# Strided attention over 16 shared keys per head, with softmax

A Trainium2 kernel in Tile, and a series of changes to it. Each change is traced through the code, then its result is given.

The 96 heads are handled as 24 groups of four, and `Program` records each step as an op on one engine with the names it reads and writes. `plan` turns those names into semaphore waits and tracks what each engine already knows of the others. DVE transposes bf16 queries into `qt`, PE forms scores in `sc_ps`, DVE and ACT do the maximum, exponential and sums, POOL scales into `wt`, PE transposes and multiplies by `v_all`, and ACT evicts `o_ps` to `out_sb` for the stores. The PE steps after setup run in a loop of 13 turns of two groups, which waits only on the counted gates `turned`, `weighted`, `free0` and `free1` and subtracts 2 from each per turn. Gated ops increment their gate and not their engine's own semaphore.

## The reference

~~~python
import numpy as np
def setup_inputs():
    batch, heads, seq, dim = (8, 12, 1024, 64)
    return {'Q': np.random.randn(batch, heads, seq, dim).astype(np.float32), 'K': np.random.randn(batch, heads, seq, dim).astype(np.float32), 'V': np.random.randn(batch, heads, seq, dim).astype(np.float32), 'stride': 64}
def reference(Q: np.ndarray, K: np.ndarray, V: np.ndarray, stride: int) -> np.ndarray:
    batch, heads, seq, dim = Q.shape
    scale = 1.0 / np.sqrt(dim)
    result = np.zeros_like(V)
    for i in range(seq):
        attend_positions = np.arange(0, seq, stride)
        q = Q[:, :, i:i + 1, :].copy()
        k = K[:, :, attend_positions, :].copy()
        v = V[:, :, attend_positions, :].copy()
        scores = np.einsum('bhqd,bhkd->bhqk', q, k) * scale
        weights = np.exp(scores - np.max(scores, axis=-1, keepdims=True))
        weights = weights / (np.sum(weights, axis=-1, keepdims=True) + 1e-10)
        result[:, :, i, :] = np.einsum('bhqk,bhkd->bhqd', weights, v)[:, :, 0, :]
    return result.astype(np.float32)
import numpy as _np_drawn
_drawn = setup_inputs
def setup_inputs():
    _np_drawn.random.seed(228257001)
    return _drawn()
~~~

## The kernel

This version passes the check below.

~~~python
import dataclasses
import math
from contextlib import ExitStack
import concourse.bass as bass
import concourse.tile as tile
from concourse import bass_utils, mybir
from concourse._compat import with_exitstack
FP32 = mybir.dt.float32
BF16 = mybir.dt.bfloat16
I16 = mybir.dt.int16
I32 = mybir.dt.int32
AF = mybir.ActivationFunctionType
ALU = mybir.AluOpType
def _ap_with(ap: bass.AP, new_ap, extra_offset: int = 0) -> bass.AP:
    return dataclasses.replace(
        ap, ap=[list(p) for p in new_ap], offset=ap.offset + extra_offset
    )
def _copy(nc, out: bass.AP, in_: bass.AP):
    sides = [
        mybir.BassSymbolicTensorAccessPattern(
            ap=side.ap, dtype=side.dtype, bass_ap=side,
            is_dma=True, for_custom_bir_dma=True,
        )
        for side in (in_, out)
    ]
    return nc.sync.add_instruction(
        mybir.InstDMACopy(
            name=nc.get_next_instruction_name(), engine=mybir.EngineType.SP,
            ins=sides[:1], outs=sides[1:], queue="qSPDynamicHW",
            mode="Copy",
        )
    )
class Program:
    ENGINES = ("PE", "DVE", "ACT", "POOL", "SP")
    def __init__(self, nc, tc):
        self.nc, self.tc, self.ops = nc, tc, []
        self.writer, self.readers = {}, {}
    def op(self, engine, fn, reads=(), writes=(), after=(), lane=None, gate=None, gates=(), times=1, looped=False, last=False):
        i = len(self.ops)
        deps, own = set(after), set()
        for k in reads:
            deps.add(self.writer.get(k))
            own.add(self.writer.get(k))
        for k in writes:
            deps.update(self.readers.get(k, ()))
            deps.add(self.writer.get(k))
            own.add(self.writer.get(k))
        deps.discard(None)
        for k in reads:
            self.readers.setdefault(k, []).append(i)
        for k in writes:
            self.writer[k], self.readers[k] = i, []
        self.ops.append(dict(
            engine=engine, fn=fn, lane=lane or engine, deps=deps, own=own,
            gate=gate, gates=gates, times=times, last=last, looped=looped,
        ))
        return i
    def plan(self):
        known = {e: {} for e in self.ENGINES}
        before = {e: {} for e in self.ENGINES}
        signals = set()
        carriers = {}
        for i, o in enumerate(self.ops):
            if o["gate"]:
                carriers.setdefault(o["gate"], []).extend([i] * o["times"])
        def learn(e, d):
            for k, v in self.ops[d]["done"].items():
                known[e][k] = max(known[e].get(k, -1), v)
        for i, o in enumerate(self.ops):
            e, waits, gate_waits = o["engine"], [], list(o["gates"])
            for gate, n in o["gates"]:
                assert carriers[gate][n - 1] < i, (i, gate, n)
                learn(e, carriers[gate][n - 1])
            for d in sorted(o["deps"], reverse=True):
                p = self.ops[d]
                if p["lane"] == e and (e == "PE" or d not in o["own"]):
                    continue
                if known[e].get(p["lane"], -1) >= d:
                    continue
                assert not o["looped"], ("needs more gates", i, e, d, p["lane"])
                while d is not None and self.ops[d]["gate"]:
                    later = (j for j in range(d + 1, i) if self.ops[j]["lane"] == p["lane"])
                    d = next(later, None)
                if d is None:
                    raise AssertionError(("nothing behind the gate", i, e, p["gate"]))
                else:
                    waits.append(d)
                learn(e, d)
            o["waits"], o["gates"] = waits, gate_waits
            signals.update(waits)
            done = dict(known[e])
            if o["lane"] == e:
                for k, v in before[e].items():
                    done[k] = max(done.get(k, -1), v)
                before[e] = done
            done[o["lane"]] = i
            o["done"] = done
        counts = {}
        for i, o in enumerate(self.ops):
            transfer = o["lane"] != o["engine"]
            o["step"] = 16 if transfer else int(i in signals or o["engine"] == "PE" or o["last"])
            if o["gate"]:
                assert not transfer and i not in signals, (i, o)
                o["step"] = 0
            assert o["step"] or o["gate"] or not o["looped"], (i, o)
            if o["step"]:
                counts[o["lane"]] = counts.get(o["lane"], 0) + o["step"]
            o["count"] = counts.get(o["lane"], 0)
        return counts, list(carriers)
    def emit(self, loop):
        nc = self.nc
        engines = {
            "PE": nc.tensor, "DVE": nc.vector, "ACT": nc.scalar,
            "POOL": nc.gpsimd, "SP": nc.sync,
        }
        counts, names = self.plan()
        sems = {lane: nc.alloc_semaphore(f"at_{lane}") for lane in counts}
        gates = {name: nc.alloc_semaphore(f"gate_{name}") for name in names}
        with self.tc.tile_critical(no_gpsimd_drain=True):
            for e in ("ACT", "DVE", "POOL"):
                engines[e].addr_align(128, max_nops=0)
            begun = False
            for o in self.ops:
                if o["looped"]:
                    if not begun:
                        loop(sems, gates)
                        begun = True
                    continue
                for gate, n in o["gates"]:
                    assert o["engine"] == "PE" and not begun
                    engines[o["engine"]].wait_ge(gates[gate], n)
                for d in o["waits"]:
                    p = self.ops[d]
                    engines[o["engine"]].wait_ge(sems[p["lane"]], p["count"])
                r = o["fn"]()
                if o["gate"]:
                    r.then_inc(gates[o["gate"]], o["times"])
                elif o["step"]:
                    r.then_inc(sems[o["lane"]], o["step"])
            nc.sync.wait_ge(sems["ACT"], counts["ACT"])
        stores = [(sems[lane], n) for lane, n in counts.items() if lane.startswith("out")]
        return stores, [*sems.values(), *gates.values()]
@with_exitstack
def kernel_body(
    ctx: ExitStack,
    tc: tile.TileContext,
    Q: bass.AP,
    K: bass.AP,
    V: bass.AP,
    stride: int,
    out: bass.AP,
):
    nc = tc.nc
    B, H, S, D = Q.shape
    NK = S // stride
    scale = 1.0 / math.sqrt(D)
    P = 128
    HG = 4
    NG = B * H // HG
    NC = NG // 2
    SD = S * D
    TURN = 2
    assert B * H == NG * HG and S == 1024 and D == 64 and NK == 16 and NG % TURN == 0
    QBUFS = 11
    OBUFS = 8
    RUN = 2
    sb = ctx.enter_context(tc.tile_pool(name="sb", bufs=1))
    ps = ctx.enter_context(tc.tile_pool(name="ps", bufs=1, space=bass.MemoryType.PSUM))
    edge = sb.tile([P, 32], FP32, name="edge")
    qn = [sb.tile([P, 32 * D], FP32, name=f"qn{i}") for i in range(QBUFS)]
    out_all = [sb.tile([P, RUN, 2, 16, D], FP32, name=f"out_sb{i}") for i in range(OBUFS // RUN)]
    out_sb = [out_all[i // RUN][:, i % RUN] for i in range(OBUFS)]
    k_raw = sb.tile([P, NC, D], FP32, name="k_raw")
    v_raw = sb.tile([P, NC, D], FP32, name="v_raw")
    qb = [sb.tile([P, 32 * D], BF16, name=f"qb{i}") for i in range(2)]
    qt = [sb.tile([P, 32 * D], BF16, name=f"qt{i}") for i in range(2)]
    k_bf = sb.tile([P, NC, D], BF16, name="k_bf")
    k_r = sb.tile([P, NC, D], BF16, name="k_r")
    v_bf = sb.tile([P, NC, D], BF16, name="v_bf")
    v_rep = sb.tile([P, NC, 2, D], BF16, name="v_rep")
    identity = sb.tile([P, P], BF16, name="identity")
    perm_v = sb.tile([P, 2, 2, 2, 2, NK], BF16, name="perm_v")
    s_sel = sb.tile([P, 4], BF16, name="s_sel")
    mask = sb.tile([P, 4, D], BF16, name="mask")
    k_t = sb.tile([P, NG + 4, 2, 4 * NK], BF16, name="k_t")
    v_all = [sb.tile([P, 4, D], BF16, name=f"v_all{i}") for i in range(2)]
    top = [sb.tile([P, 32], FP32, name=f"top{i}") for i in range(2)]
    low = sb.tile([P, 32, NK], FP32, name="low")
    ex = [sb.tile([P, 32, NK], FP32, name=f"ex{i}") for i in range(2)]
    total = [sb.tile([P, 32], FP32, name=f"total{i}") for i in range(2)]
    rec = [sb.tile([P, 32], FP32, name=f"rec{i}") for i in range(2)]
    wt = [sb.tile([P, 32, NK], BF16, name=f"wt{i}") for i in range(2)]
    wb_all = sb.tile([P, 2, 8, P], BF16, name="wb_all")
    wb = [wb_all[:, i] for i in range(2)]
    sc_ps = [ps.tile([P, 512], FP32, name=f"sc{i}") for i in range(2)]
    tp_ps = [ps.tile([P, 8, D], BF16, name=f"tp{i}") for i in range(2)]
    o_ps = ps.tile([P, 4, 512], FP32, name="o")
    prog = Program(nc, tc)
    op = prog.op
    stored = {}
    def load(g):
        n = 32
        op("SP", lambda: _copy(
            nc, qn[g % QBUFS],
            _ap_with(Q, [[HG * SD // n, n], [1, HG * SD // n]], g * HG * SD),
        ), writes=[f"qn{g % QBUFS}{h}" for h in range(2)], lane=f"q{g % QBUFS}")
    kv_src = [[stride * D, P], [2 * HG * SD, NC], [1, D]]
    def load_rows(name, tile_, src, lane):
        op("SP", lambda: nc.sync.dma_start(tile_, _ap_with(src, kv_src)),
           writes=[name], lane=lane)
    load_rows("k_raw", k_raw, K, f"out{OBUFS - 2}")
    load(0)
    load_rows("v_raw", v_raw, V, f"out{OBUFS - 1}")
    for g in range(1, QBUFS):
        load(g)
    op("POOL", lambda: nc.gpsimd.memset(identity, 0.0), writes=["identity"])
    op("POOL", lambda: nc.gpsimd.affine_select(
        out=identity, in_=identity, compare_op=ALU.not_equal, fill=1.0, base=0,
        pattern=[[-1, P]], channel_multiplier=1,
    ), reads=["identity"], writes=["identity"])
    id_v = identity.rearrange("p (c b a k) -> p c b a k", c=2, b=2, a=2)
    for c in range(2):
        for a in range(2):
            op("POOL", lambda c=c, a=a: nc.gpsimd.tensor_copy(
                out=perm_v[:, c, a],
                in_=id_v[:, c, :, a].unsqueeze(1).to_broadcast([P, 2, 2, NK]),
            ), reads=["identity"], writes=[f"perm{c}{a}"])
    op("POOL", lambda: nc.gpsimd.memset(k_t, 0.0),
       writes=[f"k_t{c}{s}" for c in range(2) for s in range(4)])
    op("POOL", lambda: nc.gpsimd.memset(v_all[1], 0.0), writes=["v1"])
    op("DVE", lambda: nc.vector.tensor_reduce(
        out=s_sel, in_=identity.rearrange("p (h s k) -> p s h k", h=2, s=4),
        op=ALU.max, axis=mybir.AxisListType.XY,
    ), reads=["identity"], writes=["s_sel"])
    op("POOL", lambda: nc.gpsimd.tensor_copy(
        out=mask, in_=s_sel.unsqueeze(2).to_broadcast([P, 4, D])
    ), reads=["s_sel"], writes=["mask"])
    op("POOL", lambda: nc.gpsimd.memset(wb_all, 0.0),
       writes=[f"wb{i}{a}" for i in range(2) for a in range(2)])
    def key_rows():
        op("ACT", lambda: nc.scalar.copy(k_bf, k_raw), reads=["k_raw"], writes=["k_bf"])
        op("DVE", lambda: nc.vector.transpose(
            k_r.rearrange("p n d -> p (n d)").bitcast(I32),
            k_bf.rearrange("p n d -> p (n d)").bitcast(I32),
        ), reads=["k_bf"], writes=["k_r"])
    def keys(c, h, engine):
        src, dst = 32 * (2 * c + h // 2), 32 * h
        col = 32 * (h % 2) + NK * (h // 2)
        fn = {"DVE": nc.vector.tensor_copy, "ACT": nc.scalar.copy}[engine]
        op(engine, lambda: fn(
            k_t[dst : dst + 32, c : NG : 2, :, col : col + NK],
            k_r[src : src + 32].rearrange(
                "p n (a k f) -> p a n f k", a=2, f=2
            )[:, h % 2],
        ), reads=["k_r"], writes=[f"k_t{c}{h}"])
    def value_rows(n):
        rows = o_ps[:, 2 * n : 2 * n + 2, 0 : NC // 2 * D].rearrange("p c (n d) -> p c n d", d=D)
        def products():
            for c in range(2):
                r = nc.tensor.matmul(
                    rows[:, c], lhsT=perm_v[:, c].rearrange("p a i b k -> p (a i b k)"),
                    rhs=v_bf[:, 6 * n : 6 * n + 6], start=True, stop=True,
                )
            return r
        op("PE", products, reads=["v_bf"] + [f"perm{c}{a}" for c in range(2) for a in range(2)],
           writes=[f"o{n}"])
        op("ACT", lambda: nc.scalar.copy(
            v_rep[:, 6 * n : 6 * n + 6].rearrange("p n c d -> p c n d"), rows
        ), reads=[f"o{n}"], writes=[f"v_rep{n}"])
    def values(g):
        op("POOL", lambda: nc.gpsimd.tensor_tensor(
            out=v_all[g % 2], in0=mask,
            in1=v_rep[:, g // 2, g % 2].unsqueeze(1).to_broadcast([P, 4, D]), op=ALU.mult,
        ), reads=["mask", f"v_rep{g // 12}"], writes=[f"v{g % 2}"])
    half = 16 * D
    def cast(g, shared):
        q, b = qn[g % QBUFS], qb[g % 2]
        if shared:
            op("ACT", lambda: nc.scalar.copy(b[:, half:], q[:, half:]),
               reads=[f"qn{g % QBUFS}1"], writes=[f"qb{g % 2}1"])
            op("POOL", lambda: nc.gpsimd.tensor_copy(out=b[:, 0:half], in_=q[:, 0:half]),
               reads=[f"qn{g % QBUFS}0"], writes=[f"qb{g % 2}0"])
        else:
            op("POOL", lambda: nc.gpsimd.tensor_copy(out=b, in_=q),
               reads=[f"qn{g % QBUFS}{h}" for h in range(2)],
               writes=[f"qb{g % 2}{h}" for h in range(2)])
    def transpose(g):
        k_in = {0: "0", 1: "1"}.get(g)
        words = qt[g % 2].bitcast(I32)
        if g >= NG:
            op("DVE", lambda: nc.vector.memset(qt[g % 2][:, 0:2], 0.0), reads=["low"], writes=[f"qt{g % 2}"],
               gate="turned")
            return
        op("DVE", lambda: nc.vector.transpose(
            _ap_with(words, [words.ap[0], [1, 2], [D, 16], [2, 32]]), qb[g % 2].bitcast(I32),
        ), reads=[f"qb{g % 2}0", f"qb{g % 2}1"] + [f"k_t{k_in}{h}" for h in range(4) if k_in],
           writes=[f"qt{g % 2}"], gate="turned")
    def score_products(g, k):
        for i in range(8):
            for f in range(2):
                r = nc.tensor.matmul(
                    _ap_with(
                        sc_ps[g % 2], [sc_ps[g % 2].ap[0], [64, 2], [1, 32]],
                        extra_offset=128 * (i // 2) + 32 * (i % 2),
                    ),
                    lhsT=_ap_with(qt[g % 2], [qt[g % 2].ap[0], [2, P]], extra_offset=2 * P * i + f),
                    rhs=k_t[:, k, f], start=f == 0, stop=f == 1,
                )
        return r
    def scores(g, looped):
        op("PE", None if looped else lambda: score_products(g, g),
           reads=[f"qt{g % 2}"] + [f"k_t{g % 2}{h}" for h in range(4)],
           writes=[f"sc{g % 2}"], gates=[("turned", g + 1)], looped=looped)
    def largest(g):
        s = sc_ps[g % 2].rearrange("p (t k) -> p t k", k=NK)
        m = top[g % 2]
        op("DVE", lambda: nc.vector.tensor_reduce(
            out=m, in_=s, op=ALU.max, axis=mybir.AxisListType.X,
        ), reads=[f"sc{g % 2}"], writes=[f"top{g % 2}"])
        op("DVE", lambda: nc.vector.tensor_tensor(
            out=low, in0=s, in1=m.unsqueeze(2).to_broadcast([P, 32, NK]), op=ALU.subtract,
        ), reads=[f"sc{g % 2}", f"top{g % 2}"], writes=["low"])
    def raise_(g):
        op("ACT", lambda: nc.scalar.activation(
            out=ex[g % 2], in_=low, func=AF.Exp, bias=0.0, scale=scale,
        ), reads=["low"], writes=[f"ex{g % 2}"])
    def sums(g):
        op("DVE", lambda: nc.vector.tensor_reduce(
            out=total[g % 2], in_=ex[g % 2], op=ALU.add, axis=mybir.AxisListType.X,
        ), reads=[f"ex{g % 2}"], writes=[f"total{g % 2}"])
        op("DVE", lambda: nc.vector.reciprocal(rec[g % 2], total[g % 2]),
           reads=[f"total{g % 2}"], writes=[f"rec{g % 2}"])
    def weights(g):
        if g >= NG:
            op("POOL", lambda: nc.gpsimd.memset(wt[g % 2][:, 0:1, 0:2], 0.0), writes=[f"wt{g % 2}"], gate="weighted")
            return
        op("POOL", lambda: nc.gpsimd.tensor_tensor(
            out=wt[g % 2], in0=ex[g % 2],
            in1=rec[g % 2].unsqueeze(2).to_broadcast([P, 32, NK]), op=ALU.mult,
        ), reads=[f"ex{g % 2}", f"rec{g % 2}"], writes=[f"wt{g % 2}"], gate="weighted")
    def turn_products(g):
        for c in range(4):
            r = nc.tensor.transpose(
                tp_ps[g % 2][:, 2 * c : 2 * c + 2].rearrange("p a b -> p (a b)"),
                wt[g % 2][:, 8 * c : 8 * c + 8].rearrange("p t k -> p (t k)"), identity,
            )
        return r
    def turn(g, looped):
        op("PE", None if looped else lambda: turn_products(g),
           reads=[f"wt{g % 2}", "identity"], writes=[f"tp{g % 2}{a}" for a in range(2)], gates=[("weighted", g + 1)], looped=looped)
    def spread(g):
        for a in range(2):
            rows = slice(64 * a, 64 * a + 64)
            op("ACT", lambda rows=rows: nc.scalar.copy(wb[g % 2][rows, :, rows], tp_ps[g % 2][rows]),
               reads=[f"tp{g % 2}{a}"], writes=[f"wb{g % 2}{a}"])
    def output_products(g, n):
        for c in range(2 * n, 2 * n + 2):
            for u in range(2):
                r = nc.tensor.matmul(
                    _ap_with(
                        o_ps, [o_ps.ap[0], [128, 2], [256, 2], [1, D]],
                        extra_offset=512 * c + D * u,
                    ),
                    lhsT=wb[g % 2][:, 2 * c + u],
                    rhs=v_all[g % 2].rearrange("p s d -> p (s d)"), start=True, stop=True,
                )
        return r
    def outputs(g, n):
        op("PE", None, reads=[f"wb{g % 2}0", f"wb{g % 2}1", f"v{g % 2}"], writes=[f"o{n}"],
           gates=[(f"free{n}", g + 2)], looped=True)
    def evict(g, n):
        to = out_sb[g % OBUFS].rearrange("p b (c x) d -> p c b (x d)", c=4)
        half = slice(2 * n, 2 * n + 2)
        plain = g >= NG - 1 - 2 * n
        ready = [f"wb{(g + 1) % 2}0", f"wb{(g + 1) % 2}1"] * (n == 0)
        op("ACT", lambda: nc.scalar.copy(
            to[:, half], o_ps[:, half].rearrange("p c (b x) -> p c b x", b=2)
        ), reads=[f"o{n}"] + ready, writes=[f"out{g % OBUFS}.{n}"],
           after=[stored[g - OBUFS]] if g >= OBUFS and not n else [],
           gate=None if plain else f"free{n}", last=g == NG - 1 and n == 1)
        if plain:
            free([f"out{g % OBUFS}.{n}"], n)
    def free(reads, n):
        op("ACT", lambda: nc.scalar.nop(), reads=reads, gate=f"free{n}")
    def send(g, n):
        o = out_sb[g % OBUFS]
        return _copy(
            nc,
            _ap_with(out, [[16 * D, P], [2 * SD, 2 * n], [1, 16 * D]], g * HG * SD),
            _ap_with(o, [o.ap[0], [1, 1], [1, 32 * n * D]]),
        )
    def store(g, n):
        both = range(g, g + n)
        sent = op("SP", lambda: send(g, n), lane=f"out{g % OBUFS}",
                  reads=[f"out{i % OBUFS}.{n}" for i in both for n in range(2)])
        stored.update((i, sent) for i in both)
    key_rows()
    for h in range(4):
        keys(0, h, "ACT")
    cast(0, True)
    transpose(0)
    for h in range(4):
        keys(1, h, "ACT")
    scores(0, False)
    cast(1, True)
    largest(0)
    raise_(0)
    transpose(1)
    scores(1, False)
    op("ACT", lambda: nc.scalar.copy(v_bf, v_raw), reads=["v_raw"], writes=["v_bf"])
    cast(2, True)
    sums(0)
    weights(0)
    value_rows(0)
    values(0)
    value_rows(1)
    for n in range(2):
        free([f"v_rep{n}"], n)
    early = dict(
        cast=(0, 1, 2), transpose=(0, 1), scores=(0, 1), largest=(0,), raise_=(0,), sums=(0,),
        weights=(0,), values=(0,),
    )
    DEPTH = 4
    turns = (NG + 2) // TURN
    ahead = 1
    def queue(g):
        for n in range(g + QBUFS + ahead if g else QBUFS, g + QBUFS + ahead + 1):
            if n < NG:
                load(n)
        first = g - g % RUN
        if g == NG - 2:
            store(g, 1)
        elif g == NG - 3 or g % RUN == RUN - 1 and g < NG - 1:
            store(first, g - first + 1)
    def at(i, stage, lag):
        g = i - lag
        if g in early.get(stage, ()):
            return
        if stage == "transpose" and 0 <= g < NG + 4:
            transpose(g)
        elif stage == "scores" and 0 <= g < NG + 4:
            scores(g, True)
        elif stage == "weights" and 0 <= g < NG + 2:
            weights(g)
        elif stage == "turn" and 0 <= g < NG + 2:
            turn(g, True)
        elif stage in ("outA", "outB") and -1 <= g < NG + 1:
            outputs(g, int(stage == "outB"))
        elif stage == "spread" and 0 <= g < NG:
            spread(g)
        elif stage in ("evA", "evB") and g == -1:
            n = int(stage == "evB")
            free([f"o{n}"] + ["wb00", "wb01"] * (1 - n), n)
        elif stage in ("evA", "evB") and 0 <= g < NG:
            evict(g, int(stage == "evB"))
        elif stage == "cast" and 0 <= g < NG:
            cast(g, False)
        elif 0 <= g < NG and stage in stages:
            stages[stage](g)
    stages = dict(sums=sums, largest=largest, raise_=raise_, queue=queue, values=values)
    ORDER = "transpose0 cast-1 turn3 spread3 sums2 outA4 largest1 evA4 outB4 evB4 values3 scores0 weights2 raise_1 queue4".split()
    for i in range(1, NG + 5):
        for step in ORDER:
            name = step.rstrip("-0123456789")
            at(i, name, int(step[len(name):]))
    def pe_stream(sems, gates):
        pe = nc.tensor
        done = sems["PE"]
        with pe.Fori(0, turns) as turn_:
            for j in range(TURN):
                pe.wait_ge(gates["turned"], j + 3)
                score_products(j, turn_ * TURN + (j + 2)).then_inc(done, 1)
                pe.wait_ge(gates["weighted"], j + 1)
                turn_products(j).then_inc(done, 1)
                for n in range(2):
                    pe.wait_ge(gates[f"free{n}"], j + 1)
                    output_products(j + 1, n).then_inc(done, 1)
            for name in ("turned", "weighted", "free0", "free1"):
                pe.sem_inc(gates[name], -TURN)
    pending, sems = prog.emit(pe_stream)
    with tc.tile_critical(sync_engine=mybir.EngineType.Pool, no_gpsimd_drain=True) as landed:
        for sem, n in pending:
            nc.gpsimd.wait_ge(sem, n)
        nc.clear_and_free_semaphores(sems)
    tc.no_sync_barrier()
    end = send(NG - 1, 1)
    tc.declare_no_dep(end.ins, landed, reason="waits for the older stores alone")
_INS = ['Q', 'K', 'V', 'stride']
_OUTS = [((8, 12, 1024, 64), 'float32')]
_NUMBERS = {'stride': 64}
def kernel(**inputs):
    import numpy as _np
    import concourse.bacc as _bacc
    import concourse.tile as _tile
    from concourse import mybir as _mybir
    from concourse.bass_utils import run_bass_kernel_spmd as _run
    nc = _bacc.Bacc("TRN2", target_bir_lowering=False, num_devices=1)
    arrays, args = {}, []
    for name in _INS:
        if name in _NUMBERS:
            args.append(_NUMBERS[name])
            continue
        a = _np.ascontiguousarray(inputs[name])
        if a.dtype.kind in "iu":
            a = a.astype(_np.int64)
        arrays[f"in_{name}_dram"] = a
        args.append(nc.dram_tensor(f"in_{name}_dram", a.shape, _mybir.dt.from_np(a.dtype), kind="ExternalInput").ap())
    for i, (shape, dtype) in enumerate(_OUTS):
        dt = _mybir.dt.from_np(_np.dtype(dtype))
        args.append(nc.dram_tensor(f"out_{i}_dram", shape, dt, kind="ExternalOutput").ap())
    with _tile.TileContext(nc) as tc:
        kernel_body(tc, *args)
    r = _run(nc, [arrays], core_ids=[0])
    got = tuple(r.results[0][f"out_{i}_dram"] for i in range(len(_OUTS)))
    return got[0]
~~~

## The check

Each version is built for the chip and then run in the instruction-level simulator with its race detector on. The run must end, and the outputs must be finite and agree with the reference within bounds. A version can fail by a data race (a PSUM bank conflict among them), a semaphore race, a deadlock, NaN or inf, wrong values, a read of memory that it has not written, or a refusal by the build. The simulator fills memory that was never written with NaN and refuses most reads of bytes that still belong to an earlier tile. Tile gives a tile its slot at its first write; tiles of one tag take their slots in the order in which the code first writes them, while other ready work may be reordered; a deadlock over slots is found when the kernel is built.

## Change 1, to the kernel above

~~~diff
--- before.py
+++ after.py
@@ -225,7 +225,7 @@
                 out=perm_v[:, c, a],
                 in_=id_v[:, c, :, a].unsqueeze(1).to_broadcast([P, 2, 2, NK]),
             ), reads=["identity"], writes=[f"perm{c}{a}"])
-    op("POOL", lambda: nc.gpsimd.memset(k_t, 0.0),
+    op("DVE", lambda: nc.vector.memset(k_t, 0.0),
        writes=[f"k_t{c}{s}" for c in range(2) for s in range(4)])
     op("POOL", lambda: nc.gpsimd.memset(v_all[1], 0.0), writes=["v1"])
     op("DVE", lambda: nc.vector.tensor_reduce(
@@ -235,7 +235,7 @@
     op("POOL", lambda: nc.gpsimd.tensor_copy(
         out=mask, in_=s_sel.unsqueeze(2).to_broadcast([P, 4, D])
     ), reads=["s_sel"], writes=["mask"])
-    op("POOL", lambda: nc.gpsimd.memset(wb_all, 0.0),
+    op("DVE", lambda: nc.vector.memset(wb_all, 0.0),
        writes=[f"wb{i}{a}" for i in range(2) for a in range(2)])
     def key_rows():
         op("ACT", lambda: nc.scalar.copy(k_bf, k_raw), reads=["k_raw"], writes=["k_bf"])
@@ -288,8 +288,8 @@
         k_in = {0: "0", 1: "1"}.get(g)
         words = qt[g % 2].bitcast(I32)
         if g >= NG:
-            op("DVE", lambda: nc.vector.memset(qt[g % 2][:, 0:2], 0.0), reads=["low"], writes=[f"qt{g % 2}"],
-               gate="turned")
+            op("DVE", lambda: nc.vector.nop(), reads=["low"], gate="turned",
+               times=1 if g == NG else 3)
             return
         op("DVE", lambda: nc.vector.transpose(
             _ap_with(words, [words.ap[0], [1, 2], [D, 16], [2, 32]]), qb[g % 2].bitcast(I32),
@@ -332,7 +332,7 @@
            reads=[f"total{g % 2}"], writes=[f"rec{g % 2}"])
     def weights(g):
         if g >= NG:
-            op("POOL", lambda: nc.gpsimd.memset(wt[g % 2][:, 0:1, 0:2], 0.0), writes=[f"wt{g % 2}"], gate="weighted")
+            op("POOL", lambda: nc.gpsimd.nop(), gate="weighted", times=2)
             return
         op("POOL", lambda: nc.gpsimd.tensor_tensor(
             out=wt[g % 2], in0=ex[g % 2],
@@ -371,15 +371,12 @@
     def evict(g, n):
         to = out_sb[g % OBUFS].rearrange("p b (c x) d -> p c b (x d)", c=4)
         half = slice(2 * n, 2 * n + 2)
-        plain = g >= NG - 1 - 2 * n
         ready = [f"wb{(g + 1) % 2}0", f"wb{(g + 1) % 2}1"] * (n == 0)
         op("ACT", lambda: nc.scalar.copy(
             to[:, half], o_ps[:, half].rearrange("p c (b x) -> p c b x", b=2)
         ), reads=[f"o{n}"] + ready, writes=[f"out{g % OBUFS}.{n}"],
            after=[stored[g - OBUFS]] if g >= OBUFS and not n else [],
-           gate=None if plain else f"free{n}", last=g == NG - 1 and n == 1)
-        if plain:
-            free([f"out{g % OBUFS}.{n}"], n)
+           gate=None if g == NG - 1 else f"free{n}", last=g == NG - 1 and n == 1)
     def free(reads, n):
         op("ACT", lambda: nc.scalar.nop(), reads=reads, gate=f"free{n}")
     def send(g, n):
@@ -396,7 +393,7 @@
         stored.update((i, sent) for i in both)
     key_rows()
     for h in range(4):
-        keys(0, h, "ACT")
+        keys(0, h, "DVE" if h >= 2 else "ACT")
     cast(0, True)
     transpose(0)
     for h in range(4):
@@ -416,6 +413,8 @@
     value_rows(1)
     for n in range(2):
         free([f"v_rep{n}"], n)
+        if n:
+            free([], n)
     early = dict(
         cast=(0, 1, 2), transpose=(0, 1), scores=(0, 1), largest=(0,), raise_=(0,), sums=(0,),
         weights=(0,), values=(0,),
@@ -436,11 +435,11 @@
         g = i - lag
         if g in early.get(stage, ()):
             return
-        if stage == "transpose" and 0 <= g < NG + 4:
+        if stage == "transpose" and 0 <= g < NG + 2:
             transpose(g)
         elif stage == "scores" and 0 <= g < NG + 4:
             scores(g, True)
-        elif stage == "weights" and 0 <= g < NG + 2:
+        elif stage == "weights" and 0 <= g <= NG:
             weights(g)
         elif stage == "turn" and 0 <= g < NG + 2:
             turn(g, True)
@@ -448,11 +447,13 @@
             outputs(g, int(stage == "outB"))
         elif stage == "spread" and 0 <= g < NG:
             spread(g)
-        elif stage in ("evA", "evB") and g == -1:
+            if g == 0:
+                free(["wb00", "wb01"], 0)
+        elif stage in ("evA", "evB") and 0 <= g < NG:
             n = int(stage == "evB")
-            free([f"o{n}"] + ["wb00", "wb01"] * (1 - n), n)
-        elif stage in ("evA", "evB") and 0 <= g < NG:
-            evict(g, int(stage == "evB"))
+            evict(g, n)
+            if g == NG - 1:
+                free([f"out{g % OBUFS}.{n}"], n)
         elif stage == "cast" and 0 <= g < NG:
             cast(g, False)
         elif 0 <= g < NG and stage in stages:
~~~

This moves the `k_t` and `wb_all` memsets and two `keys` copies to DVE, replaces the tail writes with counted nops, and gates all but the last group's `evict` calls. Two things are to be checked: whether `plan` finds an ungated ACT instruction behind each gated `evict` that `store` waits on, and whether the `weighted` nop cannot release `turn_products` before the last `wt` is written.

A gated op has `step` 0, so `plan` replaces a dependency on it by a later ungated op of the same lane from `range(d + 1, i)`. Here `evict(g, 1)` is gated for every g below 23. `queue` runs at step i = g + 4, after `raise_(g + 3)` of that step, so for g = 1, 3, ..., 19 an ungated ACT op stands behind the evict. At i = 25 `queue(21)` calls `store(20, 2)`, whose highest dependency is `evict(21, 1)`. `raise_(24)` is not created, because `at` demands `0 <= g < NG`. Only `values(22)`, `scores(25)` and `weights(23)` lie between, none on ACT. The search ends in `None` and `plan` raises.

The `weighted` nop is a second fault. It declares no access and waits for nothing, and the Trainium skill (PSUM — Partial Sum Buffer) states that a nop's increment can fire while the engine instruction ahead of it is in flight. It could stand in for `weights(23)`. `emit` calls `self.plan()` before it issues anything, so the refusal comes first.

Verdict: the build refuses it.

Result: the version was refused by the build.

~~~text
AssertionError: ('nothing behind the gate', 471, 'SP', 'free1')
  line 513, in kernel: kernel_body(tc, *args)
  line 481, in kernel_body: pending, sems = prog.emit(pe_stream)
  line 116, in emit: counts, names = self.plan()
  line 85, in plan: raise AssertionError(("nothing behind the gate", i, e, p["gate"]))
~~~

## Change 2, to the kernel above

~~~diff
--- before.py
+++ after.py
@@ -225,7 +225,7 @@
                 out=perm_v[:, c, a],
                 in_=id_v[:, c, :, a].unsqueeze(1).to_broadcast([P, 2, 2, NK]),
             ), reads=["identity"], writes=[f"perm{c}{a}"])
-    op("POOL", lambda: nc.gpsimd.memset(k_t, 0.0),
+    op("DVE", lambda: nc.vector.memset(k_t, 0.0),
        writes=[f"k_t{c}{s}" for c in range(2) for s in range(4)])
     op("POOL", lambda: nc.gpsimd.memset(v_all[1], 0.0), writes=["v1"])
     op("DVE", lambda: nc.vector.tensor_reduce(
@@ -235,7 +235,7 @@
     op("POOL", lambda: nc.gpsimd.tensor_copy(
         out=mask, in_=s_sel.unsqueeze(2).to_broadcast([P, 4, D])
     ), reads=["s_sel"], writes=["mask"])
-    op("POOL", lambda: nc.gpsimd.memset(wb_all, 0.0),
+    op("DVE", lambda: nc.vector.memset(wb_all, 0.0),
        writes=[f"wb{i}{a}" for i in range(2) for a in range(2)])
     def key_rows():
         op("ACT", lambda: nc.scalar.copy(k_bf, k_raw), reads=["k_raw"], writes=["k_bf"])
@@ -288,8 +288,8 @@
         k_in = {0: "0", 1: "1"}.get(g)
         words = qt[g % 2].bitcast(I32)
         if g >= NG:
-            op("DVE", lambda: nc.vector.memset(qt[g % 2][:, 0:2], 0.0), reads=["low"], writes=[f"qt{g % 2}"],
-               gate="turned")
+            op("DVE", lambda: nc.vector.nop(), reads=["low"], gate="turned",
+               times=1 if g == NG else 3)
             return
         op("DVE", lambda: nc.vector.transpose(
             _ap_with(words, [words.ap[0], [1, 2], [D, 16], [2, 32]]), qb[g % 2].bitcast(I32),
@@ -332,7 +332,7 @@
            reads=[f"total{g % 2}"], writes=[f"rec{g % 2}"])
     def weights(g):
         if g >= NG:
-            op("POOL", lambda: nc.gpsimd.memset(wt[g % 2][:, 0:1, 0:2], 0.0), writes=[f"wt{g % 2}"], gate="weighted")
+            op("POOL", lambda: nc.gpsimd.nop(), gate="weighted", times=2)
             return
         op("POOL", lambda: nc.gpsimd.tensor_tensor(
             out=wt[g % 2], in0=ex[g % 2],
@@ -371,15 +371,15 @@
     def evict(g, n):
         to = out_sb[g % OBUFS].rearrange("p b (c x) d -> p c b (x d)", c=4)
         half = slice(2 * n, 2 * n + 2)
-        plain = g >= NG - 1 - 2 * n
         ready = [f"wb{(g + 1) % 2}0", f"wb{(g + 1) % 2}1"] * (n == 0)
         op("ACT", lambda: nc.scalar.copy(
             to[:, half], o_ps[:, half].rearrange("p c (b x) -> p c b x", b=2)
         ), reads=[f"o{n}"] + ready, writes=[f"out{g % OBUFS}.{n}"],
            after=[stored[g - OBUFS]] if g >= OBUFS and not n else [],
-           gate=None if plain else f"free{n}", last=g == NG - 1 and n == 1)
-        if plain:
-            free([f"out{g % OBUFS}.{n}"], n)
+           gate=None if g == NG - 1 else f"free{n}", last=g == NG - 1 and n == 1)
+        if NG - 3 <= g < NG - 1 and n:
+            op("ACT", lambda: nc.scalar.nop(), reads=[f"out{g % OBUFS}.{n}"],
+               writes=[f"out{g % OBUFS}.{k}" for k in range(2)])
     def free(reads, n):
         op("ACT", lambda: nc.scalar.nop(), reads=reads, gate=f"free{n}")
     def send(g, n):
@@ -396,7 +396,7 @@
         stored.update((i, sent) for i in both)
     key_rows()
     for h in range(4):
-        keys(0, h, "ACT")
+        keys(0, h, "DVE" if h >= 2 else "ACT")
     cast(0, True)
     transpose(0)
     for h in range(4):
@@ -416,6 +416,8 @@
     value_rows(1)
     for n in range(2):
         free([f"v_rep{n}"], n)
+        if n:
+            free([], n)
     early = dict(
         cast=(0, 1, 2), transpose=(0, 1), scores=(0, 1), largest=(0,), raise_=(0,), sums=(0,),
         weights=(0,), values=(0,),
@@ -436,11 +438,11 @@
         g = i - lag
         if g in early.get(stage, ()):
             return
-        if stage == "transpose" and 0 <= g < NG + 4:
+        if stage == "transpose" and 0 <= g < NG + 2:
             transpose(g)
         elif stage == "scores" and 0 <= g < NG + 4:
             scores(g, True)
-        elif stage == "weights" and 0 <= g < NG + 2:
+        elif stage == "weights" and 0 <= g <= NG:
             weights(g)
         elif stage == "turn" and 0 <= g < NG + 2:
             turn(g, True)
@@ -448,11 +450,13 @@
             outputs(g, int(stage == "outB"))
         elif stage == "spread" and 0 <= g < NG:
             spread(g)
-        elif stage in ("evA", "evB") and g == -1:
+            if g == 0:
+                free(["wb00", "wb01"], 0)
+        elif stage in ("evA", "evB") and 0 <= g < NG:
             n = int(stage == "evB")
-            free([f"o{n}"] + ["wb00", "wb01"] * (1 - n), n)
-        elif stage in ("evA", "evB") and 0 <= g < NG:
-            evict(g, int(stage == "evB"))
+            evict(g, n)
+            if g == NG - 1:
+                free([f"out{g % OBUFS}.{n}"], n)
         elif stage == "cast" and 0 <= g < NG:
             cast(g, False)
         elif 0 <= g < NG and stage in stages:
~~~

This moves two setup memsets and two `keys` copies to DVE, uses counted tail nops, gates most `evict` calls, and adds an ACT nop after two late ones. Two things are to be checked: whether `plan` can resolve that nop's own dependency on the gated `evict` before it, and whether the `free0` and `free1` increments still match the PE loop's waits one for one.

The new nop is made inside `evict(g, 1)` for g = 21 and 22, directly after the copy. It lists the copy's output under reads and writes, so the copy is in `own`, and the skip `d not in o["own"]` does not apply. `known["ACT"]` cannot cover an op that immediately precedes. At g = 21 the copy carries `free1` and has `step` 0, so `plan` looks for an ungated ACT op in `range(d + 1, i)`. With i = d + 1 that range is empty, `d` becomes `None`, and `plan` raises at this nop, ahead of the store that follows it.

The gate counts do match. `free0` gets one from `v_rep0`, one at `spread(0)`, 23 from gated evicts and one at g = 23, which is 26. `free1` gets two in setup, 23 and one, also 26. The loop waits 13 × 2 = 26 times on each. A second fault is the `weighted` nop without accesses, which can increment while `weights(23)` is in flight; `plan` stops the build before anything is issued.

Verdict: the build refuses it.

Result: the version was refused by the build.

~~~text
AssertionError: ('nothing behind the gate', 468, 'ACT', 'free1')
  line 516, in kernel: kernel_body(tc, *args)
  line 484, in kernel_body: pending, sems = prog.emit(pe_stream)
  line 116, in emit: counts, names = self.plan()
  line 85, in plan: raise AssertionError(("nothing behind the gate", i, e, p["gate"]))
~~~

## Change 3, to the kernel above

~~~diff
--- before.py
+++ after.py
@@ -225,7 +225,7 @@
                 out=perm_v[:, c, a],
                 in_=id_v[:, c, :, a].unsqueeze(1).to_broadcast([P, 2, 2, NK]),
             ), reads=["identity"], writes=[f"perm{c}{a}"])
-    op("POOL", lambda: nc.gpsimd.memset(k_t, 0.0),
+    op("DVE", lambda: nc.vector.memset(k_t, 0.0),
        writes=[f"k_t{c}{s}" for c in range(2) for s in range(4)])
     op("POOL", lambda: nc.gpsimd.memset(v_all[1], 0.0), writes=["v1"])
     op("DVE", lambda: nc.vector.tensor_reduce(
@@ -235,7 +235,7 @@
     op("POOL", lambda: nc.gpsimd.tensor_copy(
         out=mask, in_=s_sel.unsqueeze(2).to_broadcast([P, 4, D])
     ), reads=["s_sel"], writes=["mask"])
-    op("POOL", lambda: nc.gpsimd.memset(wb_all, 0.0),
+    op("DVE", lambda: nc.vector.memset(wb_all, 0.0),
        writes=[f"wb{i}{a}" for i in range(2) for a in range(2)])
     def key_rows():
         op("ACT", lambda: nc.scalar.copy(k_bf, k_raw), reads=["k_raw"], writes=["k_bf"])
@@ -288,8 +288,8 @@
         k_in = {0: "0", 1: "1"}.get(g)
         words = qt[g % 2].bitcast(I32)
         if g >= NG:
-            op("DVE", lambda: nc.vector.memset(qt[g % 2][:, 0:2], 0.0), reads=["low"], writes=[f"qt{g % 2}"],
-               gate="turned")
+            op("DVE", lambda: nc.vector.nop(), reads=["low"], gate="turned",
+               times=1 if g == NG else 3)
             return
         op("DVE", lambda: nc.vector.transpose(
             _ap_with(words, [words.ap[0], [1, 2], [D, 16], [2, 32]]), qb[g % 2].bitcast(I32),
@@ -396,7 +396,7 @@
         stored.update((i, sent) for i in both)
     key_rows()
     for h in range(4):
-        keys(0, h, "ACT")
+        keys(0, h, "DVE" if h >= 2 else "ACT")
     cast(0, True)
     transpose(0)
     for h in range(4):
~~~

This moves the `k_t` and `wb_all` memsets and two of the `keys(0, h)` copies to DVE, and replaces the tail `qt` memsets with DVE nops carrying `times`. Two things are to be checked: whether `turned` increments beyond the PE loop's need leave every wait sound, and whether the `k_t` zeros land before both engines' key copies.

The 24 transposes raise `turned` by one each and the tail nops by 1, 3, 3 and 3, in all 34. `scores(24)` needs count 25, which is the first nop, and `scores(25)` to `scores(27)` need 26 to 28, all given by the second. The first nop reads `low`, so it waits for the subtract of `largest(22)`; that subtract stands behind `transpose(23)` and has read `sc_ps[0]`. The second waits for `largest(23)`, the last reader of `sc_ps[1]`. The Trainium skill (PSUM — Partial Sum Buffer) gives VectorE a strict FIFO queue, so with those waits no nop counts ahead of a real transpose. Later tail scores overwrite banks and read `qt` buffers that no one else touches, and the excess only lifts a count whose waits are already sound.

The `k_t` memset precedes `key_rows` on DVE. Every `keys(0, h)` reads `k_r`, so ACT waits for the `k_r` transpose, and the DVE copies wait for it on DVE's own semaphore. That transpose is behind the memset in the FIFO, so the zeros land first. `transpose(0)` then reads all four `k_t0{h}` names before it raises `turned`.

Verdict: it passes the check.

Result: the version passed the check.

## Change 4, on top of change 3

~~~diff
--- before.py
+++ after.py
@@ -288,8 +288,8 @@
         k_in = {0: "0", 1: "1"}.get(g)
         words = qt[g % 2].bitcast(I32)
         if g >= NG:
-            op("DVE", lambda: nc.vector.nop(), reads=["low"], gate="turned",
-               times=1 if g == NG else 3)
+            op("DVE", lambda: nc.vector.memset(qt[g % 2][:, 0:2], 0.0), reads=["low"], writes=[f"qt{g % 2}"],
+               gate="turned")
             return
         op("DVE", lambda: nc.vector.transpose(
             _ap_with(words, [words.ap[0], [1, 2], [D, 16], [2, 32]]), qb[g % 2].bitcast(I32),
@@ -416,6 +416,8 @@
     value_rows(1)
     for n in range(2):
         free([f"v_rep{n}"], n)
+        if n:
+            free([], n)
     early = dict(
         cast=(0, 1, 2), transpose=(0, 1), scores=(0, 1), largest=(0,), raise_=(0,), sums=(0,),
         weights=(0,), values=(0,),
~~~

This restores the one-step tail memsets of `qt` on the `turned` gate and adds a second, dependency-free `free([], 1)` during setup. Two things are to be checked: whether each `outputs(g, 1)` gate count on `free1` still implies that `evict(g - 1, 1)` has read `o1`, and whether the tail `turned` increments equal what the PE loop consumes.

The carriers of `free1` now stand in this order: the nop on `v_rep1`, the new `free([], n)`, the evB nop for g = -1 at step i = 3, then `evict(0, 1)`. `outputs(0, 1)` is gated on count 2, so `learn` takes the second carrier, a setup nop. But `outputs(0, 1)` writes `o1`, and the evB nop has read `o1`, so `plan` needs PE to know that nop. The newest ACT op PE knows comes through `outputs(0, 0)`, whose `free0` count of 2 is the evA nop of step 3, and that stands before the evB nop. A wait is therefore needed, the op is looped and has only its gates, and `assert not o["looped"]` fires. The same shift makes count g + 2 mean `evict(g - 2, 1)` for later groups, one evict short of what protects `o1`.

The tail of `turned` holds: 24 transposes and four memsets give 28, and the last wait sees 28 - 24 = 4 against `j + 3` = 4. The build stops on `free1`.

Verdict: the build refuses it.

Result: the version was refused by the build.

~~~text
AssertionError: ('needs more gates', 92, 'PE', 77, 'ACT')
  line 514, in kernel: kernel_body(tc, *args)
  line 482, in kernel_body: pending, sems = prog.emit(pe_stream)
  line 116, in emit: counts, names = self.plan()
  line 80, in plan: assert not o["looped"], ("needs more gates", i, e, d, p["lane"])
~~~

## Change 5, on top of change 3

~~~diff
--- before.py
+++ after.py
@@ -288,8 +288,8 @@
         k_in = {0: "0", 1: "1"}.get(g)
         words = qt[g % 2].bitcast(I32)
         if g >= NG:
-            op("DVE", lambda: nc.vector.nop(), reads=["low"], gate="turned",
-               times=1 if g == NG else 3)
+            op("DVE", lambda: nc.vector.memset(qt[g % 2][:, 0:2], 0.0), reads=["low"], writes=[f"qt{g % 2}"],
+               gate="turned")
             return
         op("DVE", lambda: nc.vector.transpose(
             _ap_with(words, [words.ap[0], [1, 2], [D, 16], [2, 32]]), qb[g % 2].bitcast(I32),
@@ -436,7 +436,7 @@
         g = i - lag
         if g in early.get(stage, ()):
             return
-        if stage == "transpose" and 0 <= g < NG + 4:
+        if stage == "transpose" and 0 <= g < NG + 2:
             transpose(g)
         elif stage == "scores" and 0 <= g < NG + 4:
             scores(g, True)
~~~

This restores the one-step tail memsets of `qt` on the `turned` gate and ends the `transpose` stage at `NG + 2` instead of `NG + 4`. Two things are to be checked: whether each tail memset waits for the `scores` that read its `qt` buffer, and whether `turned` has a carrier for every count the PE loop's `scores` wait on.

Each tail memset declares a write of `qt{g % 2}`, so `plan` adds edges to the readers of that name. For g = 24 that reader is `scores(22)` and for g = 25 it is `scores(23)`. `largest(22)` and `largest(23)` stand earlier on DVE and read the `sc` results of those same products, so before each memset DVE has already waited for its reader on PE's semaphore. The memsets that exist are ordered after the reads of their buffers.

The carriers of `turned` are 24 transposes for g = 0 to 23 and one memset each for g = 24 and 25, since each op has `times` 1 and the stage now ends below `NG + 2` = 26. The list holds 26 entries, indices 0 to 25. The `scores` stage still runs to g = 27 with gate `("turned", g + 1)`. `scores(25)` uses index 25, the last. `scores(26)` asks for count 27, and `carriers[gate][n - 1]` indexes entry 26, which does not exist, so `plan` breaks there. The PE loop likewise has 13 turns and would find 26 - 24 = 2 where it waits for 3.

Verdict: the build refuses it.

Result: the version was refused by the build.

~~~text
IndexError: list index out of range
  line 512, in kernel: kernel_body(tc, *args)
  line 480, in kernel_body: pending, sems = prog.emit(pe_stream)
  line 116, in emit: counts, names = self.plan()
  line 72, in plan: assert carriers[gate][n - 1] < i, (i, gate, n)
~~~

## Change 6, on top of change 3

~~~diff
--- before.py
+++ after.py
@@ -288,8 +288,8 @@
         k_in = {0: "0", 1: "1"}.get(g)
         words = qt[g % 2].bitcast(I32)
         if g >= NG:
-            op("DVE", lambda: nc.vector.nop(), reads=["low"], gate="turned",
-               times=1 if g == NG else 3)
+            op("DVE", lambda: nc.vector.nop(), reads=["low"], writes=[f"qt{g % 2}"],
+               gate="turned")
             return
         op("DVE", lambda: nc.vector.transpose(
             _ap_with(words, [words.ap[0], [1, 2], [D, 16], [2, 32]]), qb[g % 2].bitcast(I32),
@@ -332,7 +332,7 @@
            reads=[f"total{g % 2}"], writes=[f"rec{g % 2}"])
     def weights(g):
         if g >= NG:
-            op("POOL", lambda: nc.gpsimd.memset(wt[g % 2][:, 0:1, 0:2], 0.0), writes=[f"wt{g % 2}"], gate="weighted")
+            op("POOL", lambda: nc.gpsimd.nop(), writes=[f"wt{g % 2}"], gate="weighted")
             return
         op("POOL", lambda: nc.gpsimd.tensor_tensor(
             out=wt[g % 2], in0=ex[g % 2],
~~~

This makes the tail `transpose` and `weights` steps nops that declare writes to `qt` and `wt` and raise their gates by one each. Two things are to be checked: whether the POOL nop's `weighted` increment cannot stand in for an unfinished `weights(NG - 1)`, and whether the DVE nops raise `turned` only after `largest` has read the `sc_ps` buffer about to be overwritten.

`weights(23)` writes `wt[1]` on POOL and raises `weighted` when it completes. The nop for g = 24 follows on POOL and declares only `wt0`, so its edges lead to `weights(22)` and `turn(22)`; none leads to `weights(23)`. The Trainium skill (PSUM — Partial Sum Buffer) states that a nop runs on the sequencer, which waits for earlier instructions to be dispatched and not to complete. In the loop, `turn_` = 11 has 22 subtracted. `weights(22)` makes the count 1, `weights(23)` makes it 2 and the nop makes it 3. The wait `j + 1` = 2 before `turn_products` for group 23 can thus be met by the nop's increment with `weights(23)` still writing `wt[1]`. That is a race on `weighted`, and the weights transposed can be unfinished.

On DVE the tail nops are sound. Each reads `low`; the first waits for `largest(22)`, the second for `largest(23)`, and so the old `sc_ps` values have been read. The POOL nop has no such edge to `weights(23)`.

Verdict: it fails with a semaphore race.

Result: the version failed with a semaphore race.

~~~text
SemaphoreRace: PE (I-307) waits for semaphore $121 gate_weighted >= 2, which can be met by Pool (I-961) (incremented it to 2) and also by Pool (I-979) (incremented it to 3): on hardware the wait may pass after either.
~~~

## Change 7, on top of change 3

~~~diff
--- before.py
+++ after.py
@@ -288,8 +288,8 @@
         k_in = {0: "0", 1: "1"}.get(g)
         words = qt[g % 2].bitcast(I32)
         if g >= NG:
-            op("DVE", lambda: nc.vector.nop(), reads=["low"], gate="turned",
-               times=1 if g == NG else 3)
+            op("DVE", lambda: nc.vector.memset(qt[g % 2][:, 0:2], 0.0), reads=["low"], writes=[f"qt{g % 2}"],
+               gate="turned")
             return
         op("DVE", lambda: nc.vector.transpose(
             _ap_with(words, [words.ap[0], [1, 2], [D, 16], [2, 32]]), qb[g % 2].bitcast(I32),
~~~

This replaces the counted tail nops on DVE with small memsets of `qt`, each raising `turned` by one. Two things are to be checked: whether the four tail increments bring `turned` to exactly the counts the PE loop waits on, and whether each memset is ordered after the `score_products` that last read the same `qt` buffer.

The 24 transposes and the four memsets for g = 24 to 27 raise `turned` by one each, in all 28. Before the loop PE waits for 1 and 2. In the loop it waits for `j + 3` and subtracts 2 per turn, so at `turn_` = 12 and j = 1 it needs 4, and 28 - 24 = 4. The memsets are DVE engine instructions in a strict FIFO queue and increment on completion, so count k means the first k steps are done. Each also reads `low`, so `sc_ps[0]` and `sc_ps[1]` have been read by `largest(22)` and `largest(23)` before `scores(24)` and `scores(25)` overwrite them.

The write of `qt{g % 2}` gives each memset an edge to `scores(g - 2)`. For g = 24 and 25, `largest(22)` and `largest(23)` have already made DVE wait for those products. For g = 26 and 27 DVE waits for `scores(24)` and `scores(25)`, PE counts 93 and 97: four setup steps, then four per group. Of the four memsets, `scores(24)` needs the first and `scores(25)` the first two, so no circle forms, and every read of `qt` precedes its overwrite.

Verdict: it passes the check.

Result: the version passed the check.

## Change 8, on top of change 7

~~~diff
--- before.py
+++ after.py
@@ -332,7 +332,7 @@
            reads=[f"total{g % 2}"], writes=[f"rec{g % 2}"])
     def weights(g):
         if g >= NG:
-            op("POOL", lambda: nc.gpsimd.memset(wt[g % 2][:, 0:1, 0:2], 0.0), writes=[f"wt{g % 2}"], gate="weighted")
+            op("POOL", lambda: nc.gpsimd.nop(), gate="weighted", times=2)
             return
         op("POOL", lambda: nc.gpsimd.tensor_tensor(
             out=wt[g % 2], in0=ex[g % 2],
~~~

This replaces the tail `wt` memsets in `weights` with POOL nops that declare no accesses and raise `weighted` by two each. Two things are to be checked: whether those nops cannot satisfy the PE's `weighted` wait before `weights(NG - 1)` has finished writing `wt`, and whether increments beyond what the PE loop subtracts leave its remaining waits and the semaphore clearing sound.

`weights(23)` is a POOL `tensor_tensor` that raises `weighted` on completion. The nops for g = 24 and 25 follow it on POOL with no reads and no writes, so `plan` gives them no dependency and `emit` no wait. A nop is handled by the sequencer, which needs earlier instructions only dispatched. In turn `turn_` = 11, with 22 subtracted, `weights(22)` brings the count to 1 and `weights(23)` to 2; the nops bring it to 4 and 6. PE waits for `j + 1` = 2 before `turn_products` for group 23. From a count of 1, the first nop alone can carry it past 2 while `weights(23)` is still writing `wt[1]`. The wait on `weighted` does not say which POOL step met it, and that is a semaphore race; on a chip the transposed weights can be partly old.

The surplus itself does no harm. The gate receives 24 + 4 = 28 and the loop subtracts 26, so two remain. The waits of the last turn guard products that no `spread` reads, and `nc.clear_and_free_semaphores(sems)` stands in the later critical section synced on POOL, whose waits follow both nops.

Verdict: it fails with a semaphore race.

Result: the version failed with a semaphore race.

~~~text
SemaphoreRace: PE (I-307) waits for semaphore $121 gate_weighted >= 2, which can be met by Pool (I-961) (incremented it to 2) and also by Pool (I-979) (incremented it to 4), Pool (I-992) (incremented it to 6): on hardware the wait may pass after either.
~~~
